# A change to a kernel

A Trainium2 kernel in raw Bass. Each change is traced through the code before it is run; then its result is given, and at the end why.

## The inputs

From the reference program:

~~~python
D_MODEL = 1024
BATCH = 1
SEQ = 1024
DEPTH = 1
PLE_DIM = 256
EPS = 1e-6
GLA_HEADS = 4
GLA_DK = 64
GLA_DV = 128
GLA_RANK = 16
GLA_TAU = 16.0
GLA_CHUNK = 64
GLA_WIDTH = GLA_HEADS * GLA_DV
NSA_HEADS = 8
NSA_KV_HEADS = 2
NSA_GROUP = NSA_HEADS // NSA_KV_HEADS
NSA_DH = 64
NSA_WIDTH = NSA_HEADS * NSA_DH
NSA_KVW = NSA_KV_HEADS * NSA_DH
CMP_LEN = 32
CMP_STRIDE = 16
CMP_HIDDEN = 2 * NSA_DH
SLC_BLOCK = 64
SLC_TOPN = 16
WINDOW = 512
Q_BLOCK = 128
N_BRANCH = 3
ROPE_THETA = 500000.0
ROPE_DIM = NSA_DH // 4
MIX_WIDTH = GLA_WIDTH + NSA_WIDTH
SPLIT_SIZES = [
    GLA_HEADS * GLA_DK,
    GLA_HEADS * GLA_DK,
    GLA_WIDTH,
    GLA_RANK,
    GLA_WIDTH,
    NSA_WIDTH,
    NSA_KVW, NSA_KVW,
    NSA_KVW, NSA_KVW,
    NSA_KVW, NSA_KVW,
    NSA_HEADS * N_BRANCH,
    NSA_WIDTH,
]
IN_WIDTH = int(sum(SPLIT_SIZES))
SPLIT_POINTS = [int(v) for v in np.cumsum(SPLIT_SIZES)[:-1]]
kernel_name = "hymba_gla_nsa_sandwich_ple"
_drawn_inputs = setup_inputs
def setup_inputs(seed: int = 0) -> dict:
    key = jax.random.key(seed)
    ks = jax.random.split(key, 24)
    f32 = jnp.float32
    def nrm(k, shape, scale):
        return jax.random.normal(k, shape, f32) * scale
    def gain(k, shape):
        return 1.0 + 0.01 * jax.random.normal(k, shape, f32)
    L = DEPTH
    return {
        "x": nrm(ks[0], (BATCH, SEQ, D_MODEL), 1.0),
        "p": nrm(ks[1], (DEPTH, BATCH, SEQ, PLE_DIM), 1.0),
        "pre_norm": gain(ks[2], (L, D_MODEL)),
        "w_in": nrm(ks[3], (L, D_MODEL, IN_WIDTH), D_MODEL ** -0.5),
        "gla_a_up": nrm(ks[4], (L, GLA_RANK, GLA_HEADS * GLA_DK), GLA_RANK ** -0.5),
        "gla_a_bias": nrm(ks[5], (L, GLA_HEADS * GLA_DK), 0.1),
        "gla_out_norm": gain(ks[6], (L, GLA_DV)),
        "cmp_pos_k": nrm(ks[7], (L, CMP_LEN, NSA_DH), 0.02),
        "cmp_w1_k": nrm(ks[8], (L, CMP_LEN * NSA_DH, CMP_HIDDEN), (CMP_LEN * NSA_DH) ** -0.5),
        "cmp_w2_k": nrm(ks[9], (L, CMP_HIDDEN, NSA_DH), CMP_HIDDEN ** -0.5),
        "cmp_pos_v": nrm(ks[10], (L, CMP_LEN, NSA_DH), 0.02),
        "cmp_w1_v": nrm(ks[11], (L, CMP_LEN * NSA_DH, CMP_HIDDEN), (CMP_LEN * NSA_DH) ** -0.5),
        "cmp_w2_v": nrm(ks[12], (L, CMP_HIDDEN, NSA_DH), CMP_HIDDEN ** -0.5),
        "w_out": nrm(ks[13], (L, MIX_WIDTH, D_MODEL), MIX_WIDTH ** -0.5),
        "post_norm": gain(ks[14], (L, D_MODEL)),
        "ple_proj": nrm(ks[15], (L, PLE_DIM, D_MODEL), PLE_DIM ** -0.5),
        "ple_gate": nrm(ks[16], (L, D_MODEL, D_MODEL), D_MODEL ** -0.5),
        "ple_norm": gain(ks[17], (L, D_MODEL)),
    }
def setup_inputs(seed=0):
    import zlib
    import numpy as np
    out = dict(_drawn_inputs(seed))
    spreads = {}
    factors = {'pre_norm': 4.432,
     'gla_out_norm': 46.924,
     'cmp_pos_k': 90.107,
     'cmp_pos_v': 157.159,
     'post_norm': 124.55,
     'ple_norm': 200.0,
     'gla_a_bias': 2.776}
    for name, (base, spread) in spreads.items():
        noise = np.random.default_rng([zlib.crc32(name.encode()), seed]).standard_normal(out[name].shape)
        drawn = base * np.exp(spread * noise) if base else spread * noise
        out[name] = __import__('jax').numpy.asarray(drawn.astype(out[name].dtype))
    for name, factor in factors.items():
        out[name] = (out[name] * factor).astype(out[name].dtype)
    return out
~~~

## The kernel

This version passes the check below. Parts that the changes do not touch are left out, as marked.

~~~python
from contextlib import ExitStack
import numpy as np
import concourse.bass as bass
from concourse import mybir
F32 = mybir.dt.float32
F32R = mybir.dt.float32r
BF16 = mybir.dt.bfloat16
U16 = mybir.dt.uint16
U32 = mybir.dt.uint32
ALU = mybir.AluOpType
ACT = mybir.ActivationFunctionType
FREE = mybir.AxisListType.X
P = 128
SEQ, DM = 1024, 1024
NT = SEQ // P
KD = DM // P
EPS = 1e-6
GH, GDK, GDV, RANK = 4, 64, 128, 16
# ... lines 19 to 32 left out
RROWS = 112
# ... lines 34 to 79 left out
def build_program(nc, a):
    chunks = chunk_plan()
    cidx = {c[0]: i for i, c in enumerate(chunks)}
    piece0 = [sum(c[2] for c in chunks[:i]) for i in range(len(chunks) + 1)]
    bank0 = [sum(c[3] for c in chunks[:i]) for i in range(len(chunks) + 1)]
    RAW, SPLIT = 3, 3
# ... lines 86 to 88 left out
    def region(kb):
        at = used[0]
        used[0] += int(kb * 1024)
        return at
    def sb(name, shape, dt, at):
        return nc.alloc_sbuf_tensor_at(name, shape, dt, offset=at)
# ... lines 95 to 97 left out
    R4 = region(22)
# ... lines 99 to 105 left out
    Wh = sb("w_hi", [P, SPLIT, 512], F32R, R2 + 6144)
    Wl = sb("w_lo", [P, SPLIT, 512], F32R, R2 + 12288)
# ... lines 108 to 118 left out
    AGW = sb("rank_w_lo48_hi", [P, KD, RROWS + 256], F32R, R3)
    AGL = sb("rank_w_lo256", [P, KD, 256], F32R, R3 + 11776)
# ... lines 121 to 134 left out
    def sm(name, shape, dt=F32, size=4):
# ... lines 136 to 138 left out
        at = small[0]
        small[0] += (n + 31) // 32 * 32
        assert small[0] <= R8 + int(7.9 * 1024)
        return sb(name, shape, dt, at)
# ... lines 143 to 162 left out
    HCT = sb("cmp_hT", [P, 2, 128], F32, R4)
    SC = sb("cmp_sig", [P, 2, P], F32, R4 + 1024)
    rrow = nc.dram_tensor("inv_rms_row", [1, SEQ], F32, kind="Internal").ap()
    GAU = sb("gla_a_up", [P, 256], F32, R4 + 20480)
    GGN = sb("gla_gain", [P, GDV], F32, R4 + 21504)
    GBI = sb("gla_bias", [P, 2], F32, R4 + 22016)
# ... lines 169 to 171 left out
    GB = sb("gla_b", [P, 2, SEQ], F32, R4 + 12288)
    XB = [sb(f"gla_x{i}", [P, 2, SEQ], F32, at) for i, at in enumerate((R7, R7 + 8192, R6))]
    ATT = sb("gla_att", [P, NT, GH, P], F32, R6 + 16384)
    GM = sb("gla_masks", [P, len(LEVELS), P], F32, R4 + 8192)
    DG = sb("gla_diag", [P, NT, GH], F32, R4 + 20480)
    GBL = sb("gla_decay_last", [P, 2, NT], F32, R4 + 22432)
    KTN = sb("gla_k_dec_tok", [P, NT, 256], F32, R7 + 8192)
    GS = sb("gla_state", [P, NT - 1, 2, P], F32, R4 + 12288)
# ... lines 180 to 185 left out
    PWN = sb("p_win", [P, 2, GRP, WT * P], F32, R4)
    PCM = sb("p_cmp", [P, 2, GRP, 64], F32, R4 + 20480)
# ... lines 188 to 203 left out
    GPO = sb("post_gain", [P, DM], F32, R4)
    GPL = sb("ple_gain", [P, DM], F32, R4 + 4096)
    TMP = sb("out_tmp", [P, 3, DM], F32, R4 + 8192)
    HTh = sb("hT_hi", [P, KD, SEQ], F32R, R1)
    HTl = sb("hT_lo", [P, KD, SEQ], F32R, R6)
    GATE = sb("ple_gate_e", [P, NT, DM], F32, R3)
# ... lines 210 to 215 stand in the diff
    PSUM = ctx.enter_context(nc.psum_tensor("psum", [P, 8, 512], F32))
    def bank(i):
        return PSUM[:, i, :]
    def sem(name):
        return ctx.enter_context(nc.semaphore(name))
# ... lines 221 to 248 left out
    s_wlo = sem("w_lo_made")
    s_wused = sem("w_used")
    s_bank = sem("bank_done")
# ... lines 252 to 332 left out
    s_hh = sem("h_made")
    s_htr = sem("h_turned")
    s_hhi = sem("hT_hi_made")
    s_hlo = sem("hT_lo_made")
    s_ptr = sem("p_turned")
# ... lines 338 to 343 stand in the diff
    s_tss = sem("last_sumsq")
    s_tr = sem("last_rms")
    s_to = sem("last_normed")
    s_ty = sem("last_gained")
# ... lines 348 to 351 left out
    plain = {"gv", "nq", "woA", "woB"}
    wide = {"woA", "woB", "pgA", "pgB", "ppA", "ppB"}
    def reader(c, b):
        name = chunks[c][0]
        if name in plain:
            return "A" if b % 2 == 0 else "D"
        return "A" if name in ("pgA", "pgB") else "D"
    order = [(c, b) for c in range(len(chunks)) for b in range(chunks[c][3])]
    read_count = {}
    n_read = {"A": 0, "D": 0}
    for c, b in order:
        e = reader(c, b)
        n_read[e] += 1
        read_count[c, b] = n_read[e]
    def wait_read(eng, c, b):
        eng.wait_ge(s_eva if reader(c, b) == "A" else s_evd, read_count[c, b])
    def wait_chunk_read(eng, c):
        last = {reader(c, b): b for b in range(chunks[c][3])}
        for b in last.values():
            wait_read(eng, c, b)
    piece = [(c, k) for c in range(len(chunks)) for k in range(chunks[c][2])]
    def final_piece(c):
        return chunks[c][2] - (2 if chunks[c][0] in wide else 1)
    def place(c, b):
        col, t = divmod(b, 4)
        return t + 4 * (chunks[c][0][2] == "B"), slice(512 * col, 512 * col + 512)
    used_count = []
    for c, k in piece:
        used_count.append((used_count[-1] if used_count else 0) + (c > 0 and k < final_piece(c)))
    def wait_used(eng, i):
        c, k = piece[i]
        if k < final_piece(c):
            eng.wait_ge(s_wused, used_count[i])
        elif k == chunks[c][2] - 1:
            eng.wait_ge(s_bank, bank0[c + 1])
        else:
            eng.wait_ge(s_bank, bank0[c] + 4)
    def normed(t):
        return TMP[:, t]
    def w_hi(i):
        if i < KD:
# ... lines 393 to 405 stand in the diff
        return AGR[:, i] if i < KD else raw[:, i % RAW]
    def wait_loaded(eng, i):
        if i < KD:
            eng.wait_ge(s_ag[[lo <= i < hi for lo, hi in LOADS].index(True)], 48)
        else:
            eng.wait_ge(s_raw[i % RAW], 16 * ((i - KD) // RAW + 1))
    def turned_parts(u):
        lo, hi = GROUPS[min(u // 4, 2)]
        ks = [2 * (u % 4), 2 * (u % 4) + 1] if u < KD else [u - KD]
        return [(k, lo, hi, bank(3 + u % 5)[:, n * 256:n * 256 + (hi - lo) * P]) for n, k in enumerate(ks)]
# ... lines 416 to 418 left out
    def gla_out(t, h):
        at = t % 2 * 256 + h // 2 * P
        return bank(t // 2 * 2 + h % 2)[:, at:at + P]
# ... lines 422 to 431 left out
    EARLY = 2
# ... lines 433 to 443 left out
    for s, (kv, qt, br) in enumerate(steps):
# ... lines 445 to 448 left out
    for s_, (kv_, qt_, br_) in enumerate(steps):
# ... lines 450 to 460 left out
    for e_, (s_, g_) in enumerate(events):
# ... lines 462 to 468 left out
        score_freed[s_, g_] = sorted({last_in[b_] for b_ in taken_} - {None}, key=events.index)
# ... lines 470 to 488 left out
    def buffer_free(s):
        if s < 6:
            return 0
        late = EARLY <= s // 3 < EARLY + 2 and s % 3 == 1
# ... lines 493 to 498 left out
        return max(stacks.index(x) for x in need) + 1
# ... lines 500 to 502 left out
    def attention_timeline():
        ops, after = {}, {}
# ... lines 505 to 533 left out
        for u, (kind, _, half) in enumerate(stacks):
            before = [v for v in range(u) if stack_bank[v] == stack_bank[u]]
            late = 16 if u >= soon else 0
# ... lines 537 to 638 left out
        after = {op: [d for d in after[op] if d in ops] for op in ops}
# ... lines 640 to 651 left out
        def lay(backwards, rank, weight):
# ... lines 653 to 655 left out
            missing, ready = {op: len(needs[op]) for op in ops}, dict.fromkeys(ops, 0)
            end, line = {}, []
            heads = {kind: (kind, queue[kind].pop()) for kind in kinds if queue[kind]}
            while heads:
                best = None
                for kind, op in heads.items():
# ... lines 662 to 664 left out
                    at = max(free.get(eng, 0) - overlap.get(eng, 0), ready[op])
# ... lines 666 to 701 left out
    def _(sp):
# ... lines 703 to 706 left out
        def load_rank_pieces(n):
            lo, hi = LOADS[n]
            rows, w = slice(lo * P, hi * P), a["w_in"][0]
            for at, col, size in ((0, NG_, 32), (32, GA, RANK), (48, NKC, 256)):
                sp.dma_start(AGR[:, lo:hi, at:at + size],
                             w[rows, col:col + size].rearrange("(k p) c -> p k c", p=P)).then_inc(s_ag[n], 16)
        def load_piece(i):
            c, k = piece[i]
            name = chunks[c][0]
            if i >= KD + RAW:
                sp.wait_ge(s_wlo, i - RAW + 1)
# ... lines 718 to 722 left out
            if name[:2] in ("wo", "pg", "pp"):
                w = {"wo": a["w_out"], "pg": a["ple_gate"], "pp": a["ple_proj"]}[name[:2]][0]
# ... lines 725 to 728 left out
        def even_keys(pair, half):
            cols = slice(half * 512, half * 512 + 512)
            sp.wait_ge(s_qlo, stacks.index(("k", pair, half)) + 1)
# ... lines 732 to 752 left out
        sp.wait_ge(s_wlo, KD)
        for n, (w1, w2, pe) in enumerate((("cmp_w1_k", "cmp_w2_k", "cmp_pos_k"),
# ... lines 755 to 761 left out
        for i in range(KD + RAW, piece0[cidx["nzB"]] + RAW):
            load_piece(i)
            if i == piece0[cidx["gqk"]] + 6:
                sp.wait_ge(s_rt, 2)
                sp.dma_start(rrow, RT[0:1, :]).then_inc(s_rst, 16)
            if i == piece0[cidx["nzA"]] + 5:
# ... lines 768 to 770 left out
            if i == piece0[cidx["gv"]] + 4:
# ... lines 772 to 774 left out
        for kind, n in timeline:
            if kind == "load":
                load_piece(piece0[cidx["nzB"]] + n)
            elif kind == "wo_load":
                sp.wait_ge(s_qtr, len(stacks))
                load_piece(piece0[cidx["woA"]] + n)
            elif kind == "masks":
                sp.wait_ge(s_qtr, stacks.index(("q", 3, 0)) + 1)
                sp.dma_start(MK[:], a["masks"]).then_inc(s_mk, 16)
            elif kind == "even_keys":
# ... lines 785 to 794 stand in the diff
                sp.dma_start(PR[:], a["p"][0, 0].rearrange("(t p) d -> p t d", p=P)).then_inc(s_pin, 16)
            if 0 < n <= NT:
                sp.dma_start(H[:, n - 1], a["x"][0, (n - 1) * P:n * P, :]).then_inc(s_h, 16)
            elif n == NT + 1:
                sp.dma_start(GPO[:], a["post_norm"][0].partition_broadcast(P)).then_inc(s_gn, 16)
                sp.dma_start(GPL[:], a["ple_norm"][0].partition_broadcast(P)).then_inc(s_gn, 16)
        for t in (4, 5):
            sp.wait_ge(s_hh, t + 1)
# ... lines 803 to 814 left out
    def _(pe):
# ... lines 816 to 827 left out
        def project_rank(group, k):
            lo, hi = GROUPS[group]
            pe.wait_ge(s_wlo, k + 1)
# ... lines 831 to 838 left out
            if group and last:
                mm.then_inc(s_bank, 1)
            for m in (1, 2):
                wh = AGW[:, k, RROWS + P * (m - 1):RROWS + P * m]
                wl = AGL[:, k, P * (m - 1):P * m]
                pe.matmul(out(m, P), wh, xh, start=first, stop=False)
                pe.matmul(out(m, P), wh, xl, start=False, stop=False)
                mm = pe.matmul(out(m, P), wl, xh, start=False, stop=last)
                if group and last:
                    mm.then_inc(s_bank, 1)
# ... lines 849 to 875 left out
        for k in range(KD):
# ... lines 877 to 880 left out
                    pe.matmul(bank(6 + half), CT[:, C_ONE:C_ONE + 1].to_broadcast([P, P]),
                              DR[:, half].rearrange("p t j -> p (t j)"), start=True, stop=True).then_inc(s_rrow, 1)
            if k == 6:
                pe.wait_ge(s_gau, 48)
                for ct in range(2):
                    wait_read(pe, cidx["ag"], ct)
                    rank_up(0, ct)
        def project(name, tokens, ready=None, begin=0, first_order=None, between={}):
            c = cidx[name]
            _, moving, kt, banks, _ = chunks[c]
            cuts = [(m * P, (m + 1) * P) for m in range(4)]
            for k in range(kt):
                i = piece0[c] + k
                pe.wait_ge(s_wlo, i + 1)
                wh, wl = w_hi(i), w_lo(i)
                kk, col = divmod(k, 2) if name in wide else (k, 0)
                first, final = kk == 0, k >= final_piece(c)
                xh, xl = tokens(kk)
                for b in range(4 * col, 4 * col + 4) if name in wide else range(banks):
                    if first:
                        b = first_order[b] if first_order else (b + begin) % banks
                    if first and ready:
                        ready(b)
                    elif first and c > 0 and b < chunks[c - 1][3]:
                        wait_read(pe, c - 1, b)
                    if moving:
                        lo, hi = cuts[b if name in gate_bank else b // 2]
                        ts = slice(0, 512) if name in gate_bank else slice(b % 2 * 512, b % 2 * 512 + 512)
                        ops = ((wh[:, lo:hi], xh[:, ts]), (wh[:, lo:hi], xl[:, ts]), (wl[:, lo:hi], xh[:, ts]))
                        out = bank(gate_bank[name][b] if name in gate_bank else b)[0:hi - lo, :]
                    else:
                        t = place(c, b)[0] if name in wide else b
                        ts = slice(t * P, t * P + P)
                        ops = ((xh[:, ts], wh), (xh[:, ts], wl), (xl[:, ts], wh))
                        out = bank(b)
                    for n, (lhs, rhs) in enumerate(ops):
                        mm = pe.matmul(out, lhs, rhs, start=(first and n == 0), stop=(final and n == 2))
                    if final:
                        mm.then_inc(s_bank, 1)
                    if first and b in between:
                        between[b]()
                if not final:
                    mm.then_inc(s_wused, 1)
# ... lines 924 to 932 left out
        project("gqk", xt, after_ranks, begin=6)
# ... lines 934 to 937 left out
        def diagonal(t):
# ... lines 939 to 941 left out
            for ct in range(2):
                at = t * GH + 2 * ct
                mm = pe.matmul(bank(7)[:, at:at + 64], QKP[:, ct, t * P:(t + 1) * P],
# ... lines 945 to 996 left out
        def decay_level(lev, chunk):
# ... lines 998 to 1000 left out
            for half in range(2):
# ... lines 1002 to 1006 left out
                for i in range(4):
                    t = 4 * half + i
                    for ct in range(2):
                        for par in range(2):
                            r, at = slice(64 * par, 64 * par + 64), (2 * i + ct) * 64
# ... lines 1012 to 1017 left out
        def levels_read(lev):
            def ready(b):
                pe.wait_ge(s_cp, 2 * (lev - 1) + b // 2 - 1 if b >= 4 else 2 * lev + b // 2 + 1)
            return ready
        project("gv", xt, after_compression, first_order=(0, 1, 2, 3, 6, 4, 5, 7),
                between={b: diagonals(b) for b in (0, 1, 2, 3, 6)})
# ... lines 1024 to 1050 left out
        project("gz", xt, lambda b: pe.wait_ge(s_cp, 14) if b == 7 else pe.wait_ge(s_st, b + 1), begin=7)
# ... lines 1052 to 1069 left out
        project("nzA", xt, lambda b: pe.wait_ge(s_oge, gla_out_read(gate_bank["nzA"][b])))
        def gate_piece(k):
            c = cidx["nzB"]
            i = piece0[c] + k
            pe.wait_ge(s_wlo, i + 1)
            wh, wl = Wh[:, i % SPLIT], Wl[:, i % SPLIT]
            for b in range(4):
                at = gate_bank["nzB"][b]
                if k == 0 and at in gate_bank["nzA"]:
                    wait_read(pe, cidx["nzA"], gate_bank["nzA"].index(at))
                elif k == 0:
                    pe.wait_ge(s_oge, gla_out_read(at))
# ... lines 1082 to 1086 left out
        def gate_end(b):
            c = cidx["nzB"]
            out, cols = bank(gate_bank["nzB"][b]), slice(b * P, (b + 1) * P)
            for k in range(WHOLE, KD):
                i = piece0[c] + k
                if b == 0:
                    pe.wait_ge(s_wlo, i + 1)
                wh, wl = Wh[:, i % SPLIT], Wl[:, i % SPLIT]
# ... lines 1095 to 1097 left out
                if k == KD - 1:
                    mm.then_inc(s_bank, 1)
                elif b == 3:
                    mm.then_inc(s_wused, 1)
        def stack_turn(u):
# ... lines 1103 to 1106 left out
            elif half:
                wait_read(pe, cidx["nzB"], gate_bank["nzB"].index(stack_bank[u]))
            elif stack_bank[u] >= 4:
                pe.wait_ge(s_oge, gla_out_read(stack_bank[u]))
            else:
                wait_read(pe, cidx["nzA"], gate_bank["nzA"].index(stack_bank[u]))
# ... lines 1113 to 1161 left out
        def turn(u):
# ... lines 1163 to 1169 left out
            if u == 2:
                wait_read(pe, cidx["nzB"], gate_bank["nzB"].index(6))
# ... lines 1172 to 1176 left out
            else:
                for g in range(GRP):
                    at = head_column(g)
                    mm = pe.transpose(out[:, at:at + P], probs(s)[:, g, i * P:i * P + P], ident)
            mm.then_inc(s_pt, 1)
        def values(u):
# ... lines 1183 to 1189 left out
            elif first:
                wait_read(pe, cidx["nzB"], gate_bank["nzB"].index(7))
# ... lines 1192 to 1213 left out
        for kind, n in timeline:
# ... lines 1215 to 1230 left out
        def mixed(group):
            def tokens(k):
# ... lines 1233 to 1237 left out
            return tokens
# ... lines 1239 to 1243 left out
        project("woA", mixed(0), output_bank)
        pe.wait_ge(s_pin, 16)
        for u in range(4):
            wait_read(pe, cidx["woA"], 4 + u)
# ... lines 1248 to 1251 left out
        project("woB", mixed(1), lambda b: pe.wait_ge(s_pplo, b - 3) if b >= 4 else wait_read(pe, cidx["woA"], b))
        def turn_h(group):
            pe.wait_ge(s_hh, 4 * group + 4)
# ... lines 1255 to 1260 left out
        def turned_h(group):
            def tokens(k):
                pe.wait_ge(s_hlo, KD * group + k + 1)
                return HTh[:, k], HTl[:, k]
            return tokens
        def turned_p(k):
            return pTh[:, k], pTl[:, k]
        turn_h(0)
        project("pgA", turned_h(0), lambda b: pe.wait_ge(s_hlo, b + 1))
        turn_h(1)
        project("ppA", turned_p, lambda b: pe.wait_ge(s_hlo, KD + b + 1))
        project("pgB", turned_h(1))
        c = cidx["ppB"]
        for t in range(4):
            for half, kk in ((0, 0), (0, 1), (1, 0), (1, 1)):
# ... lines 1276 to 1286 stand in the diff
    def _(act):
        chain = [0]
        def link(ins):
            chain[0] += 1
            ins.then_inc(s_a, 1)
            act.wait_ge(s_a, chain[0])
        act.wait_ge(s_const, 32)
        act.activation(first_table[:], CT[:, C_ONE:C_ONE + 2], ACT.Copy)
        act.wait_ge(s_gptr, 1)
        act.activation(gpre[:], bank(1)[:, 0:KD], ACT.Copy).then_inc(s_gpre, 1)
        act.wait_ge(s_gpre, 1)
        def split_hi(i):
            c, k = piece[i]
            w = chunks[c][4]
            wait_loaded(act, i)
            if i >= KD + SPLIT and i < len(piece) - 2 and not 0 <= i - piece0[cidx["woA"]] < 2:
                own = 0 <= i - SPLIT - piece0[cidx["woA"]] < 2
                wait_used(act, i - SPLIT - 2 * own)
            act.activation(w_hi(i)[:, 0:w], w_in(i)[:, 0:w], ACT.Copy).then_inc(s_whi, 1)
        def take_hi(u):
            act.wait_ge(s_xtr, u + 1)
            for k, lo, hi, ps in turned_parts(u):
                ins = act.activation(XTh[:, k, lo * P:hi * P], ps, ACT.Copy, scale=gpre[:, k:k + 1])
# ... lines 1310 to 1326 left out
        for k in range(SPLIT):
            split_hi(KD + k)
        for half in range(2):
            act.wait_ge(s_rrow, half + 1)
            act.activation(RT[:, half * 512:half * 512 + 512], bank(6 + half), ACT.Copy).then_inc(s_rt, 1)
        def read_out(c, banks=None):
            name = chunks[c][0]
            for b in banks or range(chunks[c][3]):
                ps, done = bank(b), bank0[c] + b + 1
                mine = reader(c, b) == "A"
                out = None
                if name in plain and mine:
                    act.wait_ge(s_bank, done)
                    scale = st[:, 2, b:b + 1] if name in ("gv", "nq") else 1.0
                    if name == "gv":
                        out = GV[:, b]
                    elif name == "nq":
                        act.wait_ge(s_kdec, 1)
                        out = NQ[:, b].rearrange("p h d -> p (h d)")
                    else:
                        t, cols = place(c, b)
                        out = MIX[:, t, cols]
                    act.activation(out, ps, ACT.Copy, scale=scale).then_inc(s_eva, 1)
                elif name == "kv3":
                    act.wait_ge(s_bank, done)
                    v = ps.rearrange("p (r w c) -> p r w c", r=2, w=2)
                    act.activation(KSW[:, b].rearrange("p (r c) d -> p r (c d)", r=2), v[:, :, 0], ACT.Copy,
                                   scale=st[:, 2, b:b + 1])
                    act.activation(VS[:, b, :, :, 0:DH], v[:, :, 1].rearrange("p r (c d) -> p r c d", c=2),
                                   ACT.Copy, scale=st[:, 2, b:b + 1]).then_inc(s_vhi, 1)
                elif name == "gz":
                    act.wait_ge(s_bank, done)
                    if b >= 2:
                        wait_read(act, c, b - 2)
                    else:
                        act.wait_ge(s_cp, 2 * len(LEVELS))
                    act.activation(SG[:, b % 2], ps, ACT.Sigmoid, scale=st[:, 2, b:b + 1]).then_inc(s_sig, 1)
                elif name == "nzA":
                    gate_sigmoid(0, b)
                elif name in ("pgA", "pgB"):
                    act.wait_ge(s_bank, done)
                    t, cols = place(c, b)
                    act.activation(GATE[:, t, cols], ps, ACT.Sigmoid).then_inc(s_eva, 1)
# ... lines 1370 to 1400 left out
        def keys_to_tokens():
            act.wait_ge(s_qdec, 1)
            for w in range(4):
                act.wait_ge(s_kt, w + 1)
                act.activation(KTN[:, 2 * w:2 * w + 2].rearrange("p t c -> p (t c)"), bank(w),
                               ACT.Copy).then_inc(s_ktn, 1)
        def gla_outputs():
            for t in range(NT):
                act.wait_ge(s_o, t // 2 * 2 + 2)
                act.activation(GV[:, t].rearrange("p (c r v) -> p c r v", c=2, r=2), gla_out_tile(t),
                               ACT.Copy).then_inc(s_oge, 1)
# ... lines 1412 to 1419 left out
        def split_chunk(name, between, start=0):
# ... lines 1421 to 1430 left out
        act.activation(CB[:], bank(7)[:, 0:2], ACT.Copy).then_inc(s_cbr, 1)
# ... lines 1432 to 1459 left out
        split_hi(piece0[cidx["nzB"]])
        split_hi(piece0[cidx["nzB"]] + 1)
        read_out(cidx["nzA"])
        def stack_hi(u):
            kind, h, half = stacks[u]
            act.wait_ge(s_qtr, u + 1)
            cols, ps = slice(half * 512, half * 512 + 512), bank(stack_bank[u])
            if kind == "q":
                for par in range(2):
                    ins = act.activation(QS[0:64, 2 * h + par, cols], ps[64 * par:64 * par + 64], ACT.Copy)
            elif kind == "k":
                ins = act.activation(k_hi(2 * h + 1)[:, cols], ps, ACT.Copy)
            else:
                ins = act.activation(KC1[:, :, 0:NCMP], ps[:, 0:P].rearrange("p (c j) -> p c j", c=2)[:, :, 0:NCMP],
                                     ACT.Copy)
# ... lines 1475 to 1482 left out
        def compressed_low(s):
# ... lines 1484 to 1490 left out
            act.activation(probs(s)[:, :, 0:NCMP], low, ACT.Copy).then_inc(s_clow, 1)
# ... lines 1492 to 1495 left out
        def tile_hi(u):
# ... lines 1497 to 1501 left out
            elif u < 3:
                act.wait_ge(s_wlo, piece0[cidx["nzB"] + 1])
            else:
                act.wait_ge(s_bank, bank0[cidx["nzB"] + 1])
            act.activation(PTh[:, u % 4, 0:w], bank(4 + u % TRING)[:, 0:w], ACT.Copy).then_inc(s_phi, 1)
        def output_half(j):
# ... lines 1508 to 1510 left out
            act.activation(OB[:], bank(7)[64:128], ACT.Copy).then_inc(s_ob, 1)
        def z_hi(u):
            act.wait_ge(s_mtr, u + 1)
            act.activation(MGh[:, u % 4, u // 4 * 512:u // 4 * 512 + 512], bank(u % 4), ACT.Copy).then_inc(s_mhi, 1)
        for kind, n in timeline:
            if kind == "z_hi":
                z_hi(n)
            elif kind == "wo_hi":
                split_hi(piece0[cidx["woA"]] + n)
# ... lines 1520 to 1529 left out
            elif kind == "gate_hi":
                split_hi(piece0[cidx["nzB"]] + n)
            elif kind == "gate_sig":
                for b in range(4):
                    gate_sigmoid(1, b)
            elif kind == "stack_hi":
                stack_hi(n)
        def squares(x, t, total, done):
            act.activation(SQ[:, t % 2], x[:, t], ACT.Square, accum_out=total[:, 0, t:t + 1]).then_inc(done, 1)
# ... lines 1539 to 1545 stand in the diff
        def turn_p():
            for u in range(4):
                act.wait_ge(s_ptr, u + 1)
                act.activation(pTh[:, u // 2, u % 2 * 512:u % 2 * 512 + 512], bank(4 + u),
                               ACT.Copy).then_inc(s_pphi, 1)
# ... lines 1551 to 1554 left out
        def turn_h(group):
            for k in range(KD):
                act.wait_ge(s_htr, KD * group + k + 1)
                act.activation(HTh[:, k, 512 * group:512 * group + 512], bank(k), ACT.Copy).then_inc(s_hhi, 1)
        def gate_squares():
            for t in range(4):
                wait_read(act, cidx["ppA"], 4 + t)
                squares(GATE, t, st2, s_ess)
        def split_nsa():
            act.wait_ge(s_nend, 2 * NT)
            for m in range(4):
# ... lines 1566 to 1576 stand in the diff
            for half in range(2):
                cols = slice(512 * half, 512 * half + 512)
                act.wait_ge(s_te, 2 * t + half + 1)
                if t >= 2:
                    act.wait_ge(s_tss, 2 * t + half - 3)
                act.activation(SQ[:, t % 2, cols], GATE[:, 4 + t, cols], ACT.Square, scale=DM ** -0.5,
                               accum_out=st2[:, half, 4 + t:5 + t]).then_inc(s_tss, 1)
    @block.gpsimd
    def _(pool):
        def inverse_rms(mean_eps, out, total, n, width, done):
            pool.tensor_scalar(mean_eps, total, 1.0 / n, EPS, ALU.mult, ALU.add).then_inc(s_mean, 1)
            mean_count[0] += 1
            pool.wait_ge(s_mean, mean_count[0])
            pool.tensor_tensor(out, mean_eps, CT[:, C_HALF:C_HALF + 1].to_broadcast([P, width]),
                               ALU.pow).then_inc(done, 1)
        mean_count = [0]
        pool.wait_ge(s_const, 32)
        def x_rms(group):
            ts = slice(4 * group, 4 * group + 4)
            pool.wait_ge(s_a, sum(t < ts.stop for t in SUM_ACT))
            pool.wait_ge(s_ssq_d, sum(t < ts.stop for t in SUM_DVE))
            inverse_rms(st[:, 1, ts], st[:, 2, ts], st[:, 0, ts], DM, 4, s_rms)
        def split_lo(i):
            c, k = piece[i]
            w = chunks[c][4]
            pool.wait_ge(s_whi, i + 1)
            if i < KD:
                pool.tensor_tensor(AGW[:, i, 0:48], AGR[:, i, 0:48], AGW[:, i, RHI:RROWS].bitcast(F32), ALU.subtract)
                pool.tensor_tensor(AGL[:, i], AGR[:, i, 48:304], AGW[:, i, RROWS:].bitcast(F32),
                                   ALU.subtract).then_inc(s_wlo, 1)
                return
            pool.tensor_tensor(w_lo(i)[:, 0:w], w_in(i)[:, 0:w],
                               w_hi(i)[:, 0:w].bitcast(F32), ALU.subtract).then_inc(s_wlo, 1)
# ... lines 1610 to 1614 left out
        def gla_rms(half):
            ts = slice(4 * GH * half, 4 * GH * half + 4 * GH)
            pool.wait_ge(s_og, 4 * half + 4)
            inverse_rms(GSS[:, 1, ts], GSS[:, 2, ts], GSS[:, 0, ts], GDV, 4 * GH, s_orms)
# ... lines 1619 to 1626 left out
        for i in range(piece0[cidx["nzB"]] + 2):
# ... lines 1628 to 1631 left out
            c, k = piece[i]
            if (chunks[c][0], k) in decayed:
                decay_keys(decayed[chunks[c][0], k])
            if chunks[c][0] == "nzA" and k == 3:
# ... lines 1636 to 1647 left out
        def compressed_less_max(s):
            x = probs(s)[:, :, 0:NCMP]
            pool.wait_ge(s_csum, compressed_count(s))
            pool.tensor_tensor(x, x, NM[:, GRP * s:GRP * s + GRP].unsqueeze(2).to_broadcast([P, GRP, NCMP]),
                               ALU.subtract).then_inc(s_csub, 1)
# ... lines 1653 to 1675 left out
        for kind, n in timeline:
            if kind == "gate_lo":
                split_lo(piece0[cidx["nzB"]] + n)
            elif kind == "wo_lo":
                split_lo(piece0[cidx["woA"]] + n)
# ... lines 1681 to 1693 left out
                gated_output(n)
            elif kind == "gates":
                gates(n)
            elif kind == "cscale":
# ... lines 1698 to 1705 stand in the diff
                    pool.wait_ge(total, n)
                    ts = slice(n - 4, n)
                    inverse_rms(stats[:, 1, ts], stats[:, 2, ts], stats[:, 0, ts], DM, 4, done)
        def last_rms(t):
            ts = slice(4 + t, 5 + t)
            pool.wait_ge(s_tss, 2 * t + 2)
            pool.tensor_scalar(st2[:, 1, ts], st2[:, 0, ts], st2[:, 1, ts], EPS, ALU.add, ALU.add).then_inc(s_mean, 1)
            mean_count[0] += 1
            pool.wait_ge(s_mean, mean_count[0])
            pool.tensor_tensor(st2[:, 2, ts], st2[:, 1, ts], CT[:, C_HALF:C_HALF + 1], ALU.pow).then_inc(s_tr, 1)
# ... lines 1716 to 1726 left out
    def _(dve):
# ... lines 1728 to 1741 left out
        def take_lo(u):
            dve.wait_ge(s_xhi, u + 1)
            for k, lo, hi, ps in turned_parts(u):
                cols = slice(lo * P, hi * P)
                ins = dve.scalar_tensor_tensor(XTl[:, k, cols], ps, gpre[:, k:k + 1], XTh[:, k, cols].bitcast(F32),
                                               ALU.mult, ALU.subtract)
# ... lines 1748 to 1766 left out
        def read_out(c, banks=None):
            name = chunks[c][0]
            for b in banks or range(chunks[c][3]):
                ps, done = bank(b), bank0[c] + b + 1
                mine = reader(c, b) == "D"
                if not mine:
                    continue
                if name in plain:
                    dve.wait_ge(s_bank, done)
                    if name in ("gv", "nq"):
                        out = GV[:, b] if name == "gv" else NQ[:, b].rearrange("p h d -> p (h d)")
                        dve.tensor_scalar(out, ps, st[:, 2, b:b + 1], None, ALU.mult).then_inc(s_evd, 1)
                        continue
                    t, cols = place(c, b)
                    dve.tensor_copy(MIX[:, t, cols], ps).then_inc(s_evd, 1)
                elif name == "gqk":
                    dve.wait_ge(s_bank, done)
                    cols = slice(b % 2 * 512, b % 2 * 512 + 512)
                    dve.scalar_tensor_tensor(GQK[:, b // 2, cols], ps, GDK ** -0.5 if b < 4 else 1.0, RT[:, cols],
# ... lines 1786 to 1794 left out
                elif name == "ag":
                    half, m = divmod(b, 3)
                    cols = slice(half * 512, half * 512 + 512)
                    dve.wait_ge(s_bank, done)
# ... lines 1799 to 1814 left out
                elif name in ("ppA", "ppB"):
                    dve.wait_ge(s_bank, done)
                    t, cols = place(c, b)
                    g = GATE[:, t, cols]
                    dve.tensor_tensor(g, ps, g, ALU.mult).then_inc(s_evd, 1)
# ... lines 1820 to 1847 left out
        def level_diff(lev):
# ... lines 1849 to 1852 left out
            dve.tensor_tensor(x[:].rearrange("p c (n z) -> p (c n) z", z=z), b2,
                              b2[:, :, z // 2 - 1:z // 2].to_broadcast([P, 2 * SEQ // z, z]),
                              ALU.subtract).then_inc(s_dec_d, 1)
# ... lines 1856 to 1912 left out
        for ct in range(2):
            for t in range(NT):
                ts = slice(t * P, (t + 1) * P)
# ... lines 1916 to 1943 left out
        dve.tensor_tensor(XB[2][:].rearrange("p c (t j) -> p (c t) j", j=P),
                          b3[:, :, P - 1:P].to_broadcast([P, 2 * NT, P]), b3, ALU.subtract).then_inc(s_ddk, 1)
# ... lines 1946 to 1985 left out
        def gate_z(half, b):
            name, cols = ("nzA", "nzB")[half], slice(half * 512, half * 512 + 512)
            dve.wait_ge(s_bank, bank0[cidx[name]] + b + 1)
# ... lines 1989 to 1993 left out
        def stack_lo(u):
            kind, h, half = stacks[u]
            dve.wait_ge(s_qhi, u + 1)
            cols, ps = slice(half * 512, half * 512 + 512), bank(stack_bank[u])
# ... lines 1998 to 2052 left out
        def tile_lo(u):
# ... lines 2054 to 2056 left out
            if u < 4:
                dve.wait_ge(s_bank, bank0[cidx["nzB"] + 1])
            dve.tensor_tensor(PTl[:, u % 4, 0:w], bank(4 + u % TRING)[:, 0:w], PTh[:, u % 4, 0:w].bitcast(F32),
                              ALU.subtract).then_inc(s_plo, 1)
# ... lines 2061 to 2074 left out
        def z_lo(u):
            cols = slice(u // 4 * 512, u // 4 * 512 + 512)
            dve.wait_ge(s_mhi, u + 1)
            dve.tensor_tensor(MGl[:, u % 4, cols], bank(u % 4), MGh[:, u % 4, cols].bitcast(F32),
                              ALU.subtract).then_inc(s_mlo, 1)
        for kind, n in timeline:
# ... lines 2081 to 2096 left out
        for m in range(4):
            dve.wait_ge(s_nhi, m + 1)
            dve.tensor_tensor(MNl[:, m], NZ[:, m], MNh[:, m].bitcast(F32), ALU.subtract).then_inc(s_nlo, 1)
        def add_normed(x, t, stats, gain, done):
            link(dve.scalar_tensor_tensor(TMP[:, t % 3], x[:, t], stats[:, 2, t:t + 1], gain[:],
                                          ALU.mult, ALU.mult))
            dve.tensor_tensor(H[:, t], H[:, t], TMP[:, t % 3], ALU.add).then_inc(done, 1)
        def make_h(group):
            dve.wait_ge(s_hr, group + 1)
            for t in range(4 * group, 4 * group + 4):
                add_normed(MIX, t, st, GPO, s_hh)
        def turn_h(group):
            for k in range(KD):
                cols = slice(group * 512, group * 512 + 512)
                dve.wait_ge(s_hhi, KD * group + k + 1)
                dve.tensor_tensor(HTl[:, k, cols], bank(k), HTh[:, k, cols].bitcast(F32),
                                  ALU.subtract).then_inc(s_hlo, 1)
        read_out(cidx["woA"])
        for u in range(4):
            cols = slice(u % 2 * 512, u % 2 * 512 + 512)
            dve.wait_ge(s_pphi, u + 1)
            dve.tensor_tensor(pTl[:, u // 2, cols], bank(4 + u), pTh[:, u // 2, cols].bitcast(F32),
                              ALU.subtract).then_inc(s_pplo, 1)
# ... lines 2120 to 2122 left out
        read_out(cidx["woB"])
        turn_h(0)
        make_h(1)
        turn_h(1)
        read_out(cidx["ppA"])
        dve.wait_ge(s_er, 1)
        for t in range(4):
            add_normed(GATE, t, st2, GPL, s_eo)
        def last_e(t, half):
            cols = slice(512 * half, 512 * half + 512)
            dve.wait_ge(s_bank, bank0[cidx["ppB"]] + 2 * t + half + 1)
            g = GATE[:, 4 + t, cols]
            dve.tensor_tensor(g, bank(4 * half + t), g, ALU.mult).then_inc(s_te, 1)
        def last_out(t):
            dve.wait_ge(s_tr, t + 1)
            dve.scalar_tensor_tensor(normed(t)[:], GATE[:, 4 + t], st2[:, 2, 4 + t:5 + t], GPL[:],
                                     ALU.mult, ALU.mult).then_inc(s_to, 1)
        def last_tile(t):
            y = (TMP[:, 2], YL[:])[t - 2]
            dve.wait_ge(s_te, 2 * t + 2)
            dve.tensor_tensor(y, GATE[:, 4 + t], GPL[:], ALU.mult).then_inc(s_ty, 1)
            dve.wait_ge(s_ty, t - 1)
            dve.wait_ge(s_tr, t + 1)
            for half in range(2):
                cols = slice(512 * half, 512 * half + 512)
                dve.scalar_tensor_tensor(H[:, 4 + t, cols], y[:, cols], st2[:, 2, 4 + t:5 + t], H[:, 4 + t, cols],
                                         ALU.mult, ALU.add).then_inc(s_tf, 1)
        dve.wait_ge(s_eo, 4)
        for t in range(4):
            last_e(t, 0)
            last_e(t, 1)
            if t in (1, 2):
                last_out(t - 1)
        last_tile(2)
        last_tile(3)
    ctx.close()
_INS = ["x", "p", "pre_norm", "w_in", "gla_a_up", "gla_a_bias", "gla_out_norm", "cmp_pos_k", "cmp_w1_k",
        "cmp_w2_k", "cmp_pos_v", "cmp_w1_v", "cmp_w2_v", "w_out", "post_norm", "ple_proj", "ple_gate",
        "ple_norm"]
def kernel(**inputs):
    import numpy as _np
# ... lines 2164 to 2177 left out
~~~

## The check

Each version is built for the chip and then run in the instruction-level simulator with its race detector on. The run must end, and the outputs must be finite and agree with the reference within bounds. A version can fail by a data race, a semaphore race, a deadlock, NaN or inf, wrong values, a read of memory that it has not written, or a refusal by the build. The simulator fills memory that was never written with NaN and refuses most reads of bytes that still belong to an earlier tile.

## Change 1, to the kernel above

~~~diff
--- before.py
+++ after.py
@@ -210,6 +210,7 @@
     SQ = sb("squares", [P, 2, DM], F32, R5 + 8192)
     PR = sb("p_tok", [P, NT, PLE], F32, R5)
     WX = sb("w_last", [P, 2, 2, 512], F32R, R5)
+    WXR = [sb(f"w_last_raw{j}", [P, 512], F32, at) for j, at in enumerate((R4 + 20480, R4))]
     YL = sb("gained_last", [P, DM], F32, R4)
     pTh = sb("pT_ple_hi", [P, 2, SEQ], F32R, R7)
     pTl = sb("pT_ple_lo", [P, 2, SEQ], F32R, R7 + 8192)
@@ -338,6 +339,9 @@
     s_pphi = sem("p_hi_made")
     s_pplo = sem("p_lo_made")
     s_ess = sem("e_sumsq")
+    s_lastraw = sem("w_last_raw_in")
+    s_lasthi = sem("w_last_hi_made")
+    s_lastlo = sem("w_last_lo_made")
     s_er = sem("e_rms")
     s_eo = sem("out_made")
     s_te = sem("last_e_made")
@@ -393,13 +397,11 @@
             return AGW[:, i, RHI:]
         if 0 <= i - piece0[cidx["woA"]] < 2:
             return WEh[i - piece0[cidx["woA"]]][:]
-        late = i - (len(piece) - 2)
-        return Wh[:, i % SPLIT] if late < 0 else WX[:, late, 0]
+        return Wh[:, i % SPLIT]
     def w_lo(i):
         if 0 <= i - piece0[cidx["woA"]] < 2:
             return WEl[i - piece0[cidx["woA"]]][:]
-        late = i - (len(piece) - 2)
-        return Wl[:, i % SPLIT] if late < 0 else WX[:, late, 1]
+        return Wl[:, i % SPLIT]
     def w_in(i):
         if 0 <= i - piece0[cidx["woA"]] < 2:
             return WE[i - piece0[cidx["woA"]]][:]
@@ -785,10 +787,15 @@
                 even_keys(n % 2, n // 2)
             elif kind == "odd_keys":
                 odd_keys(n % 2, n // 2)
-        for i in range(piece0[cidx["woA"]] + 2, len(piece)):
+        for i in range(piece0[cidx["woA"]] + 2, len(piece) - 2):
             if i < piece0[cidx["woA"]] + 2 + RAW:
                 sp.wait_ge(s_pv, max(u for u in range(len(units)) if u % 4 == i % RAW) + 1)
             load_piece(i)
+            if i == piece0[cidx["pgB"]] + 4:
+                sp.dma_start(WXR[0][:], a["ple_proj"][0, P:2 * P, 0:512]).then_inc(s_lastraw, 16)
+            if i == piece0[cidx["pgB"]] + 6:
+                sp.wait_ge(s_hh, NT)
+                sp.dma_start(WXR[1][:], a["ple_proj"][0, P:2 * P, 512:1024]).then_inc(s_lastraw, 16)
             n = i - piece0[cidx["woA"]] - RAW
             if n == 1:
                 sp.wait_ge(s_pv, len(units))
@@ -1276,11 +1283,16 @@
                 i, b = piece0[c] + 2 * kk + half, 4 * half + t
                 if kk == 0:
                     wait_read(pe, cidx["pgB"], b)
-                pe.wait_ge(s_wlo, i + 1)
+                if kk:
+                    pe.wait_ge(s_lastlo, half + 1)
+                    wh, wl = WX[:, half, 0], WX[:, half, 1]
+                else:
+                    pe.wait_ge(s_wlo, i + 1)
+                    wh, wl = w_hi(i), w_lo(i)
                 ts = slice((4 + t) * P, (5 + t) * P)
-                pe.matmul(bank(b), pTh[:, kk, ts], w_hi(i), start=(kk == 0), stop=False)
-                pe.matmul(bank(b), pTh[:, kk, ts], w_lo(i), start=False, stop=False)
-                mm = pe.matmul(bank(b), pTl[:, kk, ts], w_hi(i), start=False, stop=(kk == 1))
+                pe.matmul(bank(b), pTh[:, kk, ts], wh, start=(kk == 0), stop=False)
+                pe.matmul(bank(b), pTh[:, kk, ts], wl, start=False, stop=False)
+                mm = pe.matmul(bank(b), pTl[:, kk, ts], wh, start=False, stop=(kk == 1))
                 if kk == 1:
                     mm.then_inc(s_bank, 1)
     @block.scalar
@@ -1539,7 +1551,7 @@
             act.wait_ge(done, t + 1)
         def output_work(name, between, start=0):
             c = cidx[name]
-            for k in range(start, chunks[c][2]):
+            for k in range(start, chunks[c][2] - 2 * (name == "ppB")):
                 split_hi(piece0[c] + k)
                 for job in between.get(k, ()):
                     job()
@@ -1566,11 +1578,14 @@
                 if m == 2:
                     wait_used(act, piece0[cidx["woA"]] + 1)
                 act.activation(MNh[:, m], NZ[:, m], ACT.Copy).then_inc(s_nhi, 1)
+        def split_last(j):
+            act.wait_ge(s_lastraw, 16 * (j + 1))
+            act.activation(WX[:, j, 0], WXR[j][:], ACT.Copy).then_inc(s_lasthi, 1)
         output_work("woA", {3: [split_nsa]}, start=2)
         output_work("woB", {1: [lambda: read_out(cidx["woA"]), turn_p], 3: [lambda: mix_squares(0)]})
         output_work("pgA", {1: [lambda: read_out(cidx["woB"]), lambda: turn_h(0)], 3: [lambda: mix_squares(1)]})
         output_work("ppA", {1: [lambda: read_out(cidx["pgA"]), lambda: turn_h(1)]})
-        output_work("pgB", {3: [gate_squares]})
+        output_work("pgB", {3: [gate_squares], 9: [lambda: split_last(0)], 12: [lambda: split_last(1)]})
         output_work("ppB", {2: [lambda: read_out(cidx["pgB"], range(4))]})
         read_out(cidx["pgB"], range(4, 8))
         for t in range(4):
@@ -1698,8 +1713,13 @@
                 compressed_scale(n)
             elif kind == "scale":
                 scale_pool(n)
-        for i in range(piece0[cidx["woA"]] + 2, len(piece)):
+        for i in range(piece0[cidx["woA"]] + 2, len(piece) - 2):
             split_lo(i)
+            if i - piece0[cidx["pgB"]] in (9, 12):
+                j = (9, 12).index(i - piece0[cidx["pgB"]])
+                pool.wait_ge(s_lasthi, j + 1)
+                pool.tensor_tensor(WX[:, j, 1], WXR[j][:], WX[:, j, 0].bitcast(F32),
+                                   ALU.subtract).then_inc(s_lastlo, 1)
             for name, stats, total, n, done in (("woB", st, s_hss, 4, s_hr), ("pgA", st, s_hss, 8, s_hr),
                                                 ("pgB", st2, s_ess, 4, s_er)):
                 if i == piece0[cidx[name]] + 5:
~~~

### Trace

1. Hunks in order.
   - Buffers: `WXR[0]` at R4+20480 and `WXR[1]` at R4, each 512 fp32 = 2048 B per partition.
   - Semaphores: `s_lastraw`, `s_lasthi`, `s_lastlo`.
   - `w_hi`/`w_lo` lose the `late` case that led to `WX`.
   - SP: the piece loop ends at `len(piece) - 2`. Two DMAs are added, after the loads of pgB+4 and pgB+6, the second behind `s_hh` ≥ 8.
   - PE: in ppB, kk=1 waits on `s_lastlo` and takes `WX[:, half, 0/1]`. kk=0 keeps `s_wlo`.
   - ACT: `output_work` is cut by two trips for ppB. `split_last(j)` is added at pgB k=9 and k=12.
   - Pool: the loop is cut by two pieces. A subtract is added after pgB+9 and after pgB+12.

2. Bytes of `WXR[0]`. R4 is `region(22)` = 22528 B, and 20480+2048 = 22528, so it fits exactly. `TMP` covers R4+8192 to R4+20480 and ends where it begins. `PCM` shares the place, but by piece pgB+4 the SP has passed `sp.wait_ge(s_pv, len(units))`, and the output projection is well advanced. No live neighbour is printed.

3. Bytes of `WXR[1]`, R4 to R4+2048, lie over `GPO`. The last printed reader of `GPO` is `add_normed(MIX, t, st, GPO, s_hh)` for t=7, whose later add brings `s_hh` to 8. SP waits for `NT` = 8, which closes the write-after-read. `YL` also lies there. `last_tile(3)` writes it after `s_te` ≥ 8, which follows ppB's last bank, which follows `s_lastlo` ≥ 2, the Pool's final read of `WXR[1]`. That chain holds.

4. Bytes of `WX`: R5, 8192 B, over `PR`. ACT now writes it at pgB k=9. `PR` is read by the PE's transposes of p, and ACT waited for all four with `act.wait_ge(s_ptr, u + 1)` in `turn_p`, at woB k=1. `SQ` starts at R5+8192 and does not touch it. Closed.

5. Values and operands. ppB has four pieces: PE uses `piece0[c] + 2 * kk + half`, so kk=1 is pieces 2 and 3, rows P:2P, columns 0:512 and 512:1024. The DMAs fetch just these. ACT copies fp32 to F32R in SBUF. Pool subtracts in SBUF, with no PSUM operand. `s_lastlo` ≥ half+1 names the Pool's in-order results. All legal.

6. Does the SP wait on `s_hh` close a cycle? Loads from pgB+7 on stand behind it. `s_hh` = 8 needs `make_h(1)`, which needs the second `s_hr`, produced at pgA+5 on Pool, and woB's reads. These depend on pieces loaded before pgB+7. No cycle from this wait.

7. Can `s_lastraw` ≥ 16 be met by the wrong DMA? DMA 0 follows load pgB+4 and DMA 1 follows load pgB+6. By the wait `s_wlo` ≥ i-RAW+1, the latter load needs only piece pgB+3 split, while `split_last(0)` stands at k=9. Nothing waits for DMA 0 before DMA 1 is issued. The Trainium skill's DMA page states that completion is not FIFO per issuing engine, and that two DMAs in flight on one semaphore can fill each other's count. By its count alone, the wait of `split_last(0)` could be met by DMA 1's increments. Whether this is a real hazard is left open: just before it, `split_hi` of pgB+9 waits for a load that SP issues after both DMAs. `split_last(1)` waits for the full 32 and is sound.

8. The shortened ACT loop. In full it is:
   `for k in range(start, chunks[c][2] - 2 * (name == "ppB")):` / `split_hi(piece0[c] + k)` / `for job in between.get(k, ()):` / `job()`.
   For ppB, `chunks[c][2]` = 4, so k runs over 0 and 1. The unchanged call is `output_work("ppB", {2: [lambda: read_out(cidx["pgB"], range(4))]})`. Is the job at key 2 run anywhere else? Before the change, k=2 was `split_hi` of the third piece. Now k never reaches 2, and the next printed line is `read_out(cidx["pgB"], range(4, 8))`. The sigmoid reads of pgB banks 0 to 3 vanish.

9. Count of `s_eva`. All eight banks of pgB belong to reader "A", so with R reads before pgB, `read_count` for banks 0 to 7 is R+1 to R+8. ACT now performs only banks 4 to 7, each with one `then_inc(s_eva, 1)`, and stops at R+4. No later printed ACT work increments it, since ppB is read by "D".

10. PE in ppB, t=0. Half 0, kk=0 waits for R+1, which bank 4's read satisfies; the matmuls overwrite bank 0 though nobody read its gate. Half 0, kk=1 waits `s_lastlo` ≥ 1, which arrives, and `s_bank` rises by one. Half 1, kk=0 executes `wait_read(pe, cidx["pgB"], 4)`, that is `s_eva` ≥ R+5. The ceiling is R+4, so PE stops for ever.

11. What hangs on it. DVE `last_e(0, 0)` can run, using a `GATE[:, 4, 0:512]` that holds no sigmoid. `last_e(0, 1)` waits for the second ppB bank, which never comes. ACT then waits for `s_te` ≥ 2 and Pool for `s_tss` ≥ 2. The stale gate is a wrong value on the way, but no final output results from it.

12. The other cut waits. `split_hi` of the last two pieces carried no `wait_used`, and both Pool and SP drop the same two pieces, so `s_wlo` and `s_whi` stay aligned. PE asks `s_wlo` only for kk=0 pieces. Nothing more is lost.

13. Weighing. One fault stands: the lost job of steps 8 to 10, which holds on every schedule; the shared DMA semaphore of step 7 is a doubt. The certain one ranks first: the run is expected to stop with PE waiting for `s_eva` ≥ R+5. A report of a semaphore race on `s_lastraw` is the main alternative.

Verdict before the run: it deadlocks (chance of passing: 2 in 100).

### Result

The version read memory that it had not written, or went out of bounds.

~~~text
RuntimeError: Attempt to read data for sbuf tensor ple_gate_e_142 (id: 99) accessed memory that's potentially conflicting with
  - mixed_136 (line 94, 
~~~

## Trying a fix

Steps 8 and 11 found this: ple_gate_e_142 is `GATE`, whose columns 0:512 of tiles 4 to 7 lost their sigmoid writes, so the read meets mixed_136, `MIX`; the message is cut after line 94. Step 7's doubt on `s_lastraw` is removed too.

~~~diff
--- before.py
+++ after.py
@@ -796,4 +796,5 @@
             if i == piece0[cidx["pgB"]] + 6:
                 sp.wait_ge(s_hh, NT)
+                sp.wait_ge(s_lastraw, 16)
                 sp.dma_start(WXR[1][:], a["ple_proj"][0, P:2 * P, 512:1024]).then_inc(s_lastraw, 16)
             n = i - piece0[cidx["woA"]] - RAW
@@ -1587,5 +1588,5 @@
         output_work("ppA", {1: [lambda: read_out(cidx["pgA"]), lambda: turn_h(1)]})
         output_work("pgB", {3: [gate_squares], 9: [lambda: split_last(0)], 12: [lambda: split_last(1)]})
-        output_work("ppB", {2: [lambda: read_out(cidx["pgB"], range(4))]})
+        output_work("ppB", {1: [lambda: read_out(cidx["pgB"], range(4))]})
         read_out(cidx["pgB"], range(4, 8))
         for t in range(4):
~~~

Key 1 is the last trip of the shortened loop, so banks 0 to 3 are read again, in order, and `s_eva` reaches R+8. Both splits before it wait only for pgB work of the PE, so no cycle arises. The SP wait orders the second DMA's increments after the 16 that `split_last(0)` counts. What remains is a conflict with left-out users of R4 or R5, which looks unlikely. Chance of passing: 90 in 100.

The patched version passed the check.

The run confirms the two edits together; neither was tested alone, and nothing was run on a chip. The line that allocates `MIX` is left out, so that mixed_136 is `MIX` is read from its name; that its bytes meet those of `GATE` is what the message reports. The patch cures the lost job and gives up the overlap of the two `WXR` DMAs; loads after pgB+6 stand behind the new wait too. The forecast's "wait only for pgB work of the PE" is false: `wait_loaded(act, i)` also waits for a DMA. A direct call before `read_out(cidx["pgB"], range(4, 8))` would also mend the job.

## Why change 1 failed

The deciding rule is the check's refusal of a read of bytes that still belong to an earlier tile. Before the change, trip k=2 existed and ran the sigmoid reads, and PE's `wait_read` on `s_eva` kept ppB's matmuls, and so DVE's `last_e`, behind them.

A chip would be harmed too (not run): by the code, stale data replace the sigmoid, and PE then waits for R+5 while `s_eva` stops at R+4.

The trace in hindsight. Steps 8 to 10 found the lost job and the right counts. Step 11 saw that `last_e(0, 0)` uses a `GATE[:, 4, 0:512]` "that holds no sigmoid", then filed it as "a wrong value on the way". It never asked under which name those bytes were last written, though the check states that such a read is refused.

The order was printed: `last_e(0, 0)` needs only ppB's first bank, and a hang shows only once every engine has stopped. The read therefore comes first. Step 13 ranked the hang first without comparing it with that read.

Step 7 stopped short on `s_lastraw`: DMA 1's increments were ordered neither after the wait of `split_last(0)` nor after the increments it counts, but ACT had already waited, in `split_hi` of pgB+9, for a load that SP issued after both DMAs on the same queue. The failing run did not report it, though both splits ran before the refused read; the patched version orders the two DMAs as well. The skill's DMA page describes the hazard of two DMAs in flight on one semaphore.

To carry over. When a loop with jobs keyed by trip number is shortened, list the keys that no longer occur, and for each lost job find the first reader of the bytes it wrote. Where that reader can run before the engines stall, and the simulator refuses its read because the bytes were never written or still belong to an earlier tensor (it refuses most such reads, not all), the refused read is reported ahead of the hang.
